# A change to a kernel

A Trainium2 kernel in raw Bass. Each change is traced through the code before it is run; then its result is given, and at the end why.

## The inputs

From the reference program:

~~~python
D_MODEL = 1024
BATCH = 1
SEQ = 256
DEPTH = 1
DEC_BATCH = 1
DEC_SEQ = 512
PAST_LEN = 128
HEAD_DIM = 64
N_Q_HEADS = 8
N_KV_HEADS = 2
GQA_GROUP = N_Q_HEADS // N_KV_HEADS
ATTN_WIDTH = N_Q_HEADS * HEAD_DIM
KV_WIDTH = N_KV_HEADS * HEAD_DIM
WINDOW = 128
BLOCK = 128
ROPE_DIM = HEAD_DIM // 4
ROPE_THETA = 500000.0
HYENA_WIDTH = D_MODEL // 2
HYENA_ORDER = 2
SHORT_CONV = 3
FILTER_EMB = 33
FILTER_HIDDEN = 64
N_DIRS = 2
FILTER_OUT = N_DIRS * HYENA_ORDER * HYENA_WIDTH
DECAY_PCT_SHORT = 0.3
DECAY_PCT_LONG = 1.5
DECAY_TARGET = 1e-2
DECAY_SHIFT = 0.05
D_FF = 4 * D_MODEL
NORM_EPS = 1e-6
Q_END = ATTN_WIDTH
K_END = Q_END + KV_WIDTH
V_END = K_END + KV_WIDTH
HY_END = V_END + (HYENA_ORDER + 1) * HYENA_WIDTH
IN_PROJ_WIDTH = HY_END + 2 * D_MODEL
NEG_INF = -1e30
kernel_name = 'hybrid_swa_hyena_adaln_encoder'
~~~

The reference program's inputs, by name, type and shape:

~~~text
x_prompt: float32 [1, 256, 1024]
x_sample: float32 [1, 512, 1024]
c_prompt: float32 [1, 1024]
c_sample: float32 [1, 1024]
w_ada: float32 [1, 1024, 6144]
b_ada: float32 [1, 6144]
norm1_g: float32 [1, 1024]
w_in: float32 [1, 1024, 4352]
attn_sink: float32 [1, 8]
conv_w: float32 [1, 3, 1536]
conv_b: float32 [1, 1536]
filt_w1: float32 [1, 33, 64]
filt_b1: float32 [1, 64]
filt_freq1: float32 [1, 64]
filt_w2: float32 [1, 64, 64]
filt_b2: float32 [1, 64]
filt_freq2: float32 [1, 64]
filt_w3: float32 [1, 64, 2048]
hyena_bias: float32 [1, 2, 512]
w_attn_o: float32 [1, 512, 1024]
w_hyena_o: float32 [1, 512, 1024]
w_out: float32 [1, 1024, 1024]
norm2_g: float32 [1, 1024]
w_up: float32 [1, 1024, 4096]
w_down: float32 [1, 4096, 1024]
w_ada_final: float32 [1024, 2048]
b_ada_final: float32 [2048]
final_g: float32 [1024]
~~~

## The kernel

This version passes the check below. Parts that the changes do not touch are left out, as marked.

~~~python
from contextlib import ExitStack
import concourse.bass as bass
from concourse import mybir
F32 = mybir.dt.float32
F32R = mybir.dt.float32r
ALU = mybir.AluOpType
ACT = mybir.ActivationFunctionType
P = 128
D = 1024
KD = D // P
TS, TP = 512, 256
T = TS + TP
NTB = T // P
GROUPS = ((0, TS), (TS, TP))
# ... lines 15 to 27 left out
TWO_PI_B = 0.0019350051879882812
TWO_PI_C = 2 * PI - TWO_PI_A - TWO_PI_B
# ... lines 30 to 46 stand in the diff
for _n in range(len(ATT)):
    STAGES[T_HY + 1 + _n].append(("scores", _n))
VALUES_AT = {T_HY + 3 + _n: _n for _n in range(len(ATT))}
for _n in range(len(STEPS)):
    STAGES[T_GATE + 1 + 2 * _n].insert(1 if _n == 0 else 0, ("turn", _n))
# ... lines 52 to 68 stand in the diff
    return first, last - first + 1, P * (first - qb + 1)
def program(nc, a, out_T):
    with ExitStack() as ctx:
        def sem(name):
            return ctx.enter_context(nc.semaphore(name))
        def region(*layouts):
# ... lines 75 to 83 left out
            got = []
            for layout in layouts[:-1]:
                with ExitStack() as e:
                    got.append([e.enter_context(nc.sbuf_tensor(*t)) for t in layout])
            got.append([ctx.enter_context(nc.sbuf_tensor(*t)) for t in layouts[-1]])
            return got
        def sb(name, shape, dt=F32):
            return ctx.enter_context(nc.sbuf_tensor(name, shape, dt))
        raw = [sb(f"w_raw{i}", [P, KD, P]) for i in range(2)]
        whi = [sb(f"w_hi{i}", [P, KD, P], F32R) for i in range(2)]
# ... lines 94 to 100 stand in the diff
         (cos, sin, rt, vtmp, S, PT, _, mask, rot),
         (_, rawF, rawFp),
         (gst, tabFp_hi, tabIp, tabFp_lo, tabI, tabF_hi, tabF_lo, spec, cm), (hid,)) = region(
            [("n0_h", [P, 2, T], F32), ("filt_arg", [P, T], F32), ("filt_h1", [64, T], F32), ("filt_h2_hilo", [P, T], F32R),
             ("filt_zh", [P, T], F32), ("filt_red", [P, T], F32), ("filt_turn", [P, T], F32),
# ... lines 106 to 117 left out
        (cb, ring, junk), (eo, eoT_hi, Y, yeo, yfull), (xT,) = region(
            [("c_rows", [P, 2, D], F32), ("dot_ring", [P, 3, D], F32), ("dot_out", [P, D], F32)],
            [("hy_fold", [P, 1024], F32), ("hy_foldT_hi", [P, 1024], F32R), ("hy_prod", [P, 4, 2, 256], F32),
             ("hy_halves", [P, 1024], F32), ("hy_y", [P, 1024], F32)],
            [("xT", [P, KD, T], F32)])
        ((xT0, mraw), (taps, fout, fE_a, fE_b, w3h), (w3s, _, w3), (xv, qk, V), (_, eoT_lo), (_, gin),
         (_, ring2, junk2, cb2), (_, wX), (tmp, sqB, accB, tnB, hfB, yT, _)) = region(
# ... lines 125 to 134 left out
            [("ev_tmp", [P, 3, T], F32), ("n_sq", [P, T], F32), ("n_acc", [P, T], F32),
             ("n_t", [P, 2, T], F32), ("n_h", [P, 2, T], F32), ("y", [P, KD, T], F32),
             ("r4_rest", [P, T], F32)])
        NB = [(None, accA, None, hfA), (sqB, accB, tnB, hfB), (sqB, accB, tnB, hfB)]
        ident = sb("ident", [P, P])
        ones = sb("ones", [P, P])
# ... lines 141 to 146 stand in the diff
        asc = sb("norm_scale", [P, 3, KD, 2])
        fE = [fE_a, fE_b]
        sc1 = sb("scale1_sum", [P, KD, 2])
        fw12 = sb("filt_w12", [64, 64 + P])
        sink = sb("sink", [P, 8])
# ... lines 152 to 159 left out
        acc_ps = ctx.enter_context(nc.psum_tensor("acc_ps", [P, 2, 1024], F32))
        wk = ctx.enter_context(nc.psum_tensor("wk", [P, 2048], F32))
        c_d = nc.dram_tensor("c_spill", [16, P], F32).ap()
        gate_d = nc.dram_tensor("gate_spill", [P, 16 * T], F32).ap().rearrange("p (i n) -> p i n", n=T)
        spec_d = [nc.dram_tensor(f"spec{g}", [2, 2, P, (4, 2)[g] * 512], F32).ap() for g in range(2)]
        landed = [sem(f"w_landed{i}") for i in range(2)]
        hi_done, lo_done = sem("w_hi_done"), sem("w_lo_done")
        acc_ready = sem("acc_ready")
        acc_free = [sem(f"acc_free{i}") for i in range(2)]
# ... lines 169 to 177 stand in the diff
        ld_gate = [sem(f"ld_gate{i}") for i in range(2)]
# ... lines 179 to 185 stand in the diff
        f_stored = [sem(f"f_stored{i}") for i in range(4)]
        asc_done = sem("asc_done")
        m_sum, m_out, sqrt_set = sem("mod_sum"), sem("mod_out"), sem("sqrt_set")
        n_sq, n_acc, n_ps, n_std, n_rstd, n_spread, n_t, n_hf, n_hi, n_lo = (
            sem(n) for n in ("n_sq", "n_acc", "n_ps", "n_std", "n_rstd", "n_spread", "n_t", "n_hf", "n_hi", "n_lo"))
        cv_mid, cv_part = sem("cv_mid"), sem("cv_part")
        rot_ready, rope_step, rope_done = sem("rot_ready"), sem("rope_step"), sem("rope_done")
        v_turned, v_rows = sem("v_turned"), sem("v_rows_done")
        fold_done, turn_ready, turn_copied = sem("fold_done"), sem("turn_ready"), sem("turn_copied")
        fwd_ready, cross_step, prod_done = sem("fwd_ready"), sem("cross_step"), sem("prod_done")
        inv_ready, inv_copied, y_done, y_step, z_done = (
            sem(n) for n in ("inv_ready", "inv_copied", "y_done", "y_step", "z_done"))
        s_ready, s_max, s_neg, s_sd, s_es, s_exp, s_den, s_rden, s_norm = (
            sem(n) for n in ("s_ready", "s_max", "s_neg", "s_sd", "s_es", "s_exp", "s_den", "s_rden", "s_norm"))
        p_ready, p_copied, o_ready, o_copied = (sem(n) for n in ("p_ready", "p_copied", "o_ready", "o_copied"))
        sp_hi, sp_lo = sem("sp_hi"), sem("sp_lo")
        f_step, rope_mul = sem("f_step"), sem("rope_mul")
        mg_done, mg_hi, mg_lo = sem("mg_done"), sem("mg_hi"), sem("mg_lo")
        up_sq, hid_hi, hid_lo = sem("up_sq"), sem("hid_hi"), sem("hid_lo")
        y_act, y_dve, stored, stored_p = (sem(n) for n in ("y_act", "y_dve", "stored", "stored_p"))
# ... lines 206 to 212 left out
        w_adaP, w_adaT = a["w_ada_rows"], a["w_ada_cols"]
# ... lines 214 to 253 left out
        def acc(s):
            return acc_ps[:, s].rearrange("p (h n) -> p h n", n=512)[:, :, 0:HALF]
        def acc_piece(s, a, b):
            a, b = (a + 512 - HALF, b + 512 - HALF) if a >= HALF else (a, b)
            return acc_ps[:, s, a:b]
        def halves(row):
            return row.rearrange("p (h n) -> p h n", n=HALF)
        def fu_col(f):
            return 1024 * (f % 2)
        def flat(t):
            return t[:].rearrange("p k n -> p (k n)")
        def spec_out(e):
# ... lines 266 to 278 left out
        def mod_load(q, p):
            if p >= MRING:
                q.wait_ge(m_used, 2 * (p - MRING) + 2)
            g, i = divmod(p, 4)
            q.dma_start(mraw[:, 2 * (p % MRING):2 * (p % MRING) + 2], w_adaP[g, :, 2 * i:2 * i + 2]).then_inc(ld_mod[p], 16)
# ... lines 284 to 286 left out
        def _(sp):
# ... lines 288 to 293 left out
            sp.dma_start(vT[:], a["vec"]).then_inc(ld_vec, 16)
            mod_load(sp, 0)
# ... lines 296 to 307 stand in the diff
                sp.dma_start(dst[:], a[name]).then_inc(ld_rope, 16)
            sp.wait_ge(n_hi, KD)
# ... lines 310 to 312 left out
            for t in range(T_MERGE):
# ... lines 314 to 322 left out
                if t >= 21 and t % 2 and n < len(STEPS):
# ... lines 324 to 333 left out
                    for pq in range(2):
                        src = spec_d[g][rr, pq].rearrange("p (b n) -> p b n", b=4)
                        if g == 0:
                            src = src[:, :, P * ct0:P * ct0 + 256]
                        sp.dma_start(spec[:, pq], src).then_inc(ld_spec, 16)
# ... lines 339 to 370 left out
        def _(pool):
            pool.memset(ones[:], 1.0).then_inc(ones_set, 1)
            pool.memset(epsc[:], EPS).then_inc(ones_set, 1)
            mod_load(pool, 1)
# ... lines 375 to 404 stand in the diff
                    pool.wait_ge(f_free, f + 1)
                    dst = spec_d[g][r, pq].rearrange("p (s k n) -> p s k n", s=2, n=512)[:, :, kt, :]
                    pool.dma_start(dst, spec_out(e)).then_inc(f_stored[e % 4], 16)
# ... lines 408 to 414 stand in the diff
                g, ct0, nct = UNITS[u]
                c0, L = GROUPS[g]
                src = xv[:, 8 + ct0:8 + ct0 + nct, c0:c0 + L]
                back = src[:, :, ::-1]
                e4 = eo[:].rearrange("p (c e n) -> p c e n", e=2, n=L // 2)
                if n == 0:
                    for s in range(2):
                        pool.wait_ge(acc_free[s], T_GATE // 2)
                    pool.wait_ge(dot_done, 2 * DOTS_OUT)
# ... lines 424 to 430 left out
            def unfold(n):
                u, r = STEPS[n]
                g, ct0, nct = UNITS[u]
                L = GROUPS[g][1]
# ... lines 435 to 452 left out
            with pool.Fori(0, (DOTS - DOTS_OUT) // 2) as i:
                for s in range(2):
                    pool.wait_ge(dot_done, 2 * DOTS_OUT - 2 + 4 * i + 2 * s)
                    pool.dma_start(ring2[:, s], w_adaT[bass.ds(2 * i + s + DOTS_OUT, 1)].rearrange("o p n -> p (o n)"))\
                        .then_inc(ld_dot[s], 16)
# ... lines 458 to 462 left out
        def _(pe):
# ... lines 464 to 469 left out
            def gemm(t, src, parts=None, k_waits=(), between=None):
# ... lines 471 to 485 left out
                mm.then_inc(acc_ready, 1)
            def mod_row(g, k):
# ... lines 488 to 506 stand in the diff
                pe.matmul(wk[0:16, 1536:1536 + P], cact[:], ident[:], start=True, stop=True).then_inc(c_turned, 1)
            def norm_sum(q, h=0):
# ... lines 509 to 525 left out
            def side_k(s, h, k, src):
                for i, (w, x) in enumerate(((whi[s], 0), (whi[s], 1), (wlo[s], 0))):
                    mm = pe.matmul(acc_ps[:, s, 512 * h:512 * h + HALF], w[:, k, :], src[:, x, k, HALF * h:HALF * h + HALF],
                                   start=(k == 0 and i == 0), stop=(k == KD - 1 and i == 2))
                return mm
            def filt_mlp(layer):
                for c0, L in GROUPS:
# ... lines 533 to 539 stand in the diff
                c0, L = GROUPS[g]
                n_e = 2 - g
                if f == 0:
                    pe.wait_ge(z_lo, 1)
# ... lines 544 to 566 left out
                mm.then_inc(f_ready, 1)
            def first(s, k):
# ... lines 569 to 575 stand in the diff
                if k == KD - 1:
                    mm.then_inc(acc_ready, 1)
            pe.wait_ge(ld_ident, 16)
            turn_c()
            for k in range(KD):
                mod_row(0, k)
# ... lines 582 to 620 stand in the diff
                    pe.wait_ge(ld_rope, 16 * 4)
# ... lines 622 to 640 left out
            def scores(n):
                qb, kv = ATT[n]
                first, nk, _ = att_keys(qb)
# ... lines 644 to 656 left out
            def values(n):
                first, nk, _ = att_keys(ATT[n][0])
# ... lines 659 to 723 left out
            def between(t):
                slots = {1: 0, 3: 1, 4: 2, 5: 3, 6: 4}
# ... lines 726 to 731 stand in the diff
            def values_between(t):
# ... lines 733 to 837 left out
        def _(act_e):
# ... lines 839 to 841 left out
            act_e.dma_start(sink[:], a["attn_sink"].partition_broadcast(P)).then_inc(ld_sink, 16)
            def split_w(t, s=None, count=None, to=None, used=None):
                s = t % 2 if s is None else s
                act_e.wait_ge(landed[s], landed_at[t] if count is None else count)
                if used is not None:
                    act_e.wait_ge(acc_ready, used)
                elif count is not None or t >= 2:
                    act_e.wait_ge(acc_ready, uses_to(t - 2))
                act_e.activation(whi[s][:] if to is None else to[0], raw[s][:], ACT.Copy).then_inc(hi_done, 1)
# ... lines 851 to 868 left out
            def norm_std(q, h=0):
                act_e.wait_ge(n_ps, 1 if q == 0 else 2 * q + h)
                c = 0 if q == 0 else 1024
                b = slice(0, NTB) if q == 0 else slice(blocks(h)[0], blocks(h)[-1] + 1)
# ... lines 873 to 881 stand in the diff
                    last = act_e.activation(hfA[:, k % 2, c0:c0 + L], xT0[:, k, c0:c0 + L], ACT.Identity,
                                            bias=modT[:, SH1 + k, g:g + 1], scale=asc[:, 0, k, g:g + 1])
                last.then_inc(n_hf, 1)
            def norm_hi(k):
                act_e.wait_ge(n_hf, k + 1)
                act_e.activation(act[:, 0, k, :], hfA[:, k % 2, :], ACT.Copy).then_inc(n_hi, 1)
            def norm2_out(h, k):
# ... lines 889 to 892 left out
                act_e.activation(hfB[:, k % 2, half(h)], tnB[:, k % 2, half(h)], ACT.Identity,
                                 bias=modT[:, SH2 + k, h:h + 1], scale=asc[:, 1, k, h:h + 1]).then_inc(n_hf, 1)
                act_e.wait_ge(n_hf, KD + e + 1)
                act_e.activation(act[:, 0, k, half(h)], hfB[:, k % 2, half(h)], ACT.Copy).then_inc(n_hi, 1)
            def y_half(h, k):
                act_e.wait_ge(n_t, 3 * KD + KD * h + k + 1)
                act_e.activation(yT[:, k, half(h)], yT[:, k, half(h)], ACT.Identity,
                                 bias=modT[:, SHF + k, h:h + 1], scale=asc[:, 2, k, h:h + 1]).then_inc(y_act, 1)
            act_e.wait_ge(ld_vec, 16)
            act_e.activation(csig[:], vT[:, V_C:V_C + 16], ACT.Sigmoid).then_inc(csig_done, 1)
            act_e.wait_ge(ones_set, 2)
            act_e.activation(rs[:, 0:1], epsc[:], ACT.Sqrt).then_inc(sqrt_set, 1)
            act_e.wait_ge(c_turned, 1)
# ... lines 906 to 935 stand in the diff
                act_e.wait_ge(f_arg, 2)
                act_e.activation(zh[:], fb[:], ACT.Sin).then_inc(f_sin, 1)
                act_e.wait_ge(f_sin, 2)
                act_e.activation(zst[:], zh[:], ACT.Copy).then_inc(z_hi, 1)
            specs = []
            def filt_even(f):
# ... lines 942 to 946 left out
                act_e.activation(fE[len(specs) % 2][:], wk[:, fu_col(f):fu_col(f) + 512], ACT.Copy).then_inc(f_even, 1)
# ... lines 948 to 956 left out
            def turned_out(n):
                nk = att_keys(ATT[n][0])[1]
                for kb in range(nk):
                    c = bank("turned", n, kb)
                    act_e.wait_ge(p_ready, p_first[n] + kb + 1)
                    act_e.activation(PT[:, n % 2, kb, :], wk[:, c:c + 512], ACT.Copy).then_inc(p_copied, 1)
            def values_out(n):
# ... lines 964 to 967 left out
                act_e.activation(qk[h, 0:NJ, P * qb:P * qb + P], wk[h, c:c + 512].rearrange("p (j n) -> p j n", j=NJ),
                                 ACT.Copy).then_inc(o_copied, 1)
            def turn_out(n):
                for e in range(2):
# ... lines 972 to 975 left out
                    act_e.activation(eoT_hi[:, 512 * e:512 * e + 512], wk[:, c:c + 512], ACT.Copy).then_inc(turn_copied, 1)
            def tables_hi():
                act_e.wait_ge(o_copied, len(ATT))
                act_e.wait_ge(ld_fwd, 32)
                act_e.activation(tabF_hi[:], rawF[:], ACT.Copy).then_inc(tab_hi, 1)
                act_e.activation(tabFp_hi[:], rawFp[:], ACT.Copy).then_inc(tab_hi, 1)
            def inverse_out(n):
                for h in range(2):
# ... lines 984 to 987 left out
                    act_e.activation(yeo[:, 512 * h:512 * h + 512], wk[:, c:c + 512], ACT.Copy).then_inc(inv_copied, 1)
            def split_out(k):
                src = qk[:, k, :] if k < 4 else xv[:, 4 + k, :]
                act_e.activation(act[:, 0, k, :], src, ACT.Copy).then_inc(sp_hi, 1)
            run = {"scores": expo, "turned": lambda n: None, "turn": turn_out, "inverse": inverse_out,
                   "forward": lambda n: None}
            for t in range(T_MERGE):
                s = t % 2
                act_e.wait_ge(acc_ready, t + 1)
                if t == T_MERGE - 1:
                    act_e.wait_ge(o_copied, len(ATT))
                    for k in range(2):
# ... lines 1000 to 1006 stand in the diff
                    act_e.wait_ge(f_free, len(FU))
                    for i in range(4):
                        act_e.wait_ge(f_stored[i], 16 * 3)
                if t < T_V:
                    act_e.activation(halves(qk[:, t, :]), src, ACT.Copy).then_inc(acc_free[s], 1)
                elif t == T_V:
                    act_e.activation(halves(vtmp[:]), src, ACT.Copy).then_inc(acc_free[s], 1)
                elif t < T_GATE:
                    m = t - T_HY
                    act_e.activation(halves(xv[:, m, :]), src, ACT.Identity, bias=vT[:, V_CB + m:V_CB + m + 1],
                                     scale=vT[:, V_CW + 12 + m:V_CW + 13 + m]).then_inc(cv_mid, 1)
                else:
# ... lines 1019 to 1021 left out
                    act_e.activation(halves(gst[:, i % 2, :]), src, ACT.Sigmoid).then_inc(acc_free[s], 1)
                if t == T_HY:
                    act_e.wait_ge(v_turned, 1)
                    act_e.activation(V[:].rearrange("p b n -> p (b n)"), wk[:, 0:T], ACT.Copy).then_inc(v_rows, 1)
# ... lines 1026 to 1055 left out
            for m in range(KD):
                act_e.wait_ge(mg_done, m + 1)
                act_e.activation(hid[:, 0, m, :], tmp[:, 2, :] if m % 2 else sqB[:], ACT.Copy).then_inc(mg_hi, 1)
# ... lines 1059 to 1061 left out
            for u, (h, m) in enumerate(OUT_ORDER):
# ... lines 1063 to 1068 left out
                act_e.wait_ge(acc_free[u % 2], A_OUT // 2 + u // 2 + 1)
                square_half(1, u, h, m)
# ... lines 1071 to 1077 stand in the diff
            norm2_out(0, 6)
            norm2_out(0, 7)
            for k in range(KD):
                norm2_out(1, k)
            def up(c):
                with act_e.Fori(0, KD // 2) as i:
                    for s in range(2):
# ... lines 1085 to 1090 left out
                        act_e.activation(hid[:, 0, bass.ds(i * 2 + s, 1), :].rearrange("p o n -> p (o n)"),
                                         hfB[:, s, :], ACT.Copy).then_inc(hid_hi, 1)
            with act_e.Fori(0, NCH - 1) as c:
                up(c)
                with act_e.Fori(0, KD // 2) as i:
# ... lines 1096 to 1102 stand in the diff
                    split_w(t, u % 2, 16 * (landed_base + (t - T_MLP) // 2 + 1), to=w_last(u + 2),
                            used=A_MLP + 16 * (NCH - 1) + KD + u)
# ... lines 1105 to 1117 left out
        def _(dve):
            def split_w(t, s=None, count=None, to=None):
                s = t % 2 if s is None else s
                dve.wait_ge(landed[s], landed_at[t] if count is None else count)
                dve.wait_ge(hi_done, t + 1)
                hi, lo = (whi[s][:], wlo[s][:]) if to is None else to
                dve.tensor_tensor(lo, raw[s][:], hi, ALU.subtract).then_inc(lo_done, 1)
# ... lines 1125 to 1129 left out
            def norm_acc(k):
                dve.wait_ge(n_sq, k + 1)
                if k == 0:
                    dve.tensor_copy(accA[:], sqA[:, 0]).then_inc(n_acc, 1)
                else:
                    dve.wait_ge(n_acc, k)
                    dve.tensor_tensor(accA[:], accA[:], sqA[:, k % 2], ALU.add).then_inc(n_acc, 1)
            def acc_half(q, u, h):
                base = KD + 16 * (q - 1)
                dve.wait_ge(n_sq, base + u + 1)
                src = sqB[:, half(h)] if u % 2 == 0 else tnB[:, 1, half(h)]
# ... lines 1141 to 1149 left out
            def norm_scale(q):
                for g in range(2):
                    v = (V_N1, V_N2, V_NF)[q]
                    sc = (SC1, SC2, SCF)[q]
                    dve.scalar_tensor_tensor(asc[:, q, :, g], modT[:, sc:sc + KD, g], 1.0, vT[:, v:v + KD],
                                             ALU.add, ALU.mult).then_inc(asc_done, 1)
            def norm_t(k):
                if k == 0:
                    dve.wait_ge(n_spread, 1)
                dve.tensor_tensor(xT0[:, k], xT0[:, k], wk[:, 0:T], ALU.mult).then_inc(n_t, 1)
            def norm_lo(k):
                dve.wait_ge(n_hi, k + 1)
                dve.tensor_tensor(act[:, 1, k, :], hfA[:, k % 2], act[:, 0, k, :], ALU.subtract).then_inc(n_lo, 1)
            def t_half(q, h, k):
# ... lines 1164 to 1170 left out
                dve.tensor_tensor(dst, xT[:, k, half(h)], wk[:, half(h)], ALU.mult).then_inc(n_t, 1)
# ... lines 1172 to 1174 left out
            def y_half(k):
                dve.wait_ge(n_t, 4 * KD + k + 1)
# ... lines 1177 to 1211 stand in the diff
                    dve.tensor_tensor_reduce(junk[:], ring[:, i], cb[:, g], 1.0, vT[:, V_BA + mt:V_BA + mt + 1],
                                             ALU.mult, ALU.add, modT[:, mt, g:g + 1]).then_inc(dot_done, 1)
            def chain(ins):
                steps[0] += 1
                ins.then_inc(f_step, 1)
# ... lines 1217 to 1231 stand in the diff
            def arg_turns(layer):
                h = slice(0, P if layer else 64)
                chain(dve.tensor_scalar(fk[h], fa[h], 0.5 / PI, MAGIC, ALU.mult, ALU.add))
                chain(dve.tensor_scalar(fk[h], fk[h], MAGIC, None, ALU.subtract))
            def arg_rest(layer):
                h = slice(0, P if layer else 64)
                if layer == 1:
                    dve.wait_ge(f_sin, 1)
# ... lines 1240 to 1278 stand in the diff
                dve.tensor_tensor(w3[:, 0:1024], w3[:, 0:1024], w3[:, 1024:2048], ALU.subtract).then_inc(w3_sum, 1)
            def w3_low():
                for i, src in enumerate((w3s[:], w3[:, 0:1024])):
                    dve.wait_ge(w3_sum, i + 1)
                    dve.wait_ge(w3_hi, i + 1)
                    dve.tensor_tensor(w3l[:, i], src, w3h[:, i], ALU.subtract).then_inc(w3_lo, 1)
            def filt_out(f):
# ... lines 1286 to 1289 left out
                if kind == 0:
# ... lines 1291 to 1295 left out
                    dve.tensor_tensor(taps[:, p, m0:m0 + 2, :].rearrange("p m n -> p (m n)"),
                                      wk[:, fu_col(f):fu_col(f) + 1024], d[:, 2 * q:2 * q + 2, :].rearrange("p m n -> p (m n)"),
                                      ALU.mult).then_inc(f_free, 1)
# ... lines 1299 to 1326 left out
            def rope(j):
                dve.wait_ge(rot_ready, j + 1)
                if j >= 1:
                    dve.wait_ge(rope_done, j)
                dve.tensor_tensor(rt[:], wk[:, 0:T], sin[:], ALU.mult).then_inc(rope_step, 1)
                dve.tensor_tensor(qk[:, j, :], qk[:, j, :], cos[:], ALU.mult).then_inc(rope_mul, 1)
                dve.wait_ge(rope_step, j + 1)
                dve.wait_ge(rope_mul, j + 1)
                dve.tensor_tensor(qk[:, j, :], qk[:, j, :], rt[:], ALU.add).then_inc(rope_done, 1)
# ... lines 1336 to 1362 left out
            def products(n):
                dve.wait_ge(ld_spec, 32 * (n + 1))
                dve.wait_ge(tab_lo, 2)
                for b in range(4):
# ... lines 1367 to 1372 left out
                    src = wk[:, c:c + 512].rearrange("p (d n) -> p d n", d=2)
# ... lines 1374 to 1389 left out
            def combine(n):
                u, r = STEPS[n]
                g, ct0, nct = UNITS[u]
                c0, L = GROUPS[g]
                full = yfull[:].rearrange("p (c n) -> p c n", n=L)
                dve.wait_ge(y_done, n + 1)
                for ct in range(nct):
                    hb = V_HB + 4 * r + ct0 + ct
                    dve.scalar_tensor_tensor(full[:, ct, :], xv[:, 8 + ct0 + ct, c0:c0 + L], vT[:, hb:hb + 1],
                                             full[:, ct, :], ALU.mult, ALU.add).then_inc(y_step, 1)
                    steps_y[0] += 1
                dve.wait_ge(y_step, steps_y[0])
                dve.tensor_tensor(xv[:, 8 + ct0:8 + ct0 + nct, c0:c0 + L], full,
                                  xv[:, 4 * r + ct0:4 * r + ct0 + nct, c0:c0 + L], ALU.mult).then_inc(z_done, 1)
# ... lines 1404 to 1409 left out
            def split_out(k):
                src = qk[:, k, :] if k < 4 else xv[:, 4 + k, :]
                dve.wait_ge(sp_hi, k + 1)
                dve.tensor_tensor(act[:, 1, k, :], src, act[:, 0, k, :], ALU.subtract).then_inc(sp_lo, 1)
            run = {"turned": lambda n: None, "turn": turn_low, "forward": products,
                   "inverse": combine}
            for t in range(T_MERGE):
# ... lines 1417 to 1422 left out
                    for k in range(4):
                        split_out(k)
# ... lines 1425 to 1438 stand in the diff
                    if f in DOT_BESIDE:
                        dot(DOT_BESIDE[f])
# ... lines 1441 to 1451 left out
            for m in range(KD):
# ... lines 1453 to 1462 left out
                dve.tensor_tensor(mg, tmp[:, 0, :], tmp[:, 1, :], ALU.add).then_inc(mg_done, 1)
# ... lines 1464 to 1572 left out
def tables():
# ... lines 1574 to 1594 left out
    for L in (TS, TP):
# ... lines 1596 to 1603 left out
    def rows(m):
        return m.reshape(-1, P, m.shape[1]).transpose(1, 0, 2)
    for L, n in ((TS, "s"), (TP, "p")):
# ... lines 1607 to 1632 left out
def laid_out(inputs):
# ... lines 1634 to 1640 left out
    x = np.concatenate([np.asarray(inputs["x_sample"])[0], np.asarray(inputs["x_prompt"])[0]], axis=0)
    h["x_T"] = x.T.reshape(KD, P, T).transpose(1, 0, 2)
    c = np.stack([np.asarray(inputs["c_sample"])[0].reshape(KD, P), np.asarray(inputs["c_prompt"])[0].reshape(KD, P)])
# ... lines 1644 to 1650 stand in the diff
    w12[:, 64:128] = w2
    w12[:, 128:] = w2
# ... lines 1653 to 1661 stand in the diff
    w_m = np.concatenate([w_ao, np.asarray(inputs["w_hyena_o"])[0]], axis=0)
    h["w_pre"] = np.concatenate([tiles(q), tiles(w_in[:, 2 * NJ * HD:]), tiles(w_m), tiles(np.asarray(inputs["w_out"])[0])])
    h["w_up"] = tiles(np.asarray(inputs["w_up"])[0])
    down = np.asarray(inputs["w_down"])[0].reshape(NCH, D, D)
# ... lines 1666 to 1683 left out
~~~

## The check

Each version is built for the chip and then run in the instruction-level simulator with its race detector on. The run must end, and the outputs must be finite and agree with the reference within bounds. A version can fail by a data race, a semaphore race, a deadlock, NaN or inf, wrong values, a read of memory that it has not written, or a refusal by the build. The simulator fills memory that was never written with NaN and refuses most reads of bytes that still belong to an earlier tile.

## Change 1, to the kernel above

~~~diff
--- before.py
+++ after.py
@@ -30,17 +30,16 @@
 MAGIC = 12582912.0
 T_Q, T_K, T_V, T_HY, T_GATE, T_MERGE, T_OUT, T_MLP = 0, 4, 5, 6, 18, 34, 42, 54
 A_MERGE, A_OUT, A_MLP = 34, 50, 66
-DOTS = 52
-DOT0 = 12
-SDOT = 4
+DOTS = 48
+DOT0 = 16
 SH1, SC1, G1, SH2, SC2, G2, SHF, SCF = (8 * i for i in range(8))
 T_FILT = 3
-V_C, V_N1, V_N2, V_NF, V_HB, V_BA, V_CB, V_CW, V_F, V_N = 0, 16, 24, 32, 40, 48, 112, 124, 160, 164
+V_C, V_N1, V_N2, V_NF, V_HB, V_BA, V_CB, V_CW, V_F, V_SEL, V_N = 0, 16, 24, 32, 40, 48, 112, 124, 160, 164, 166
 UNITS = ((0, 0, 2), (0, 2, 2), (1, 0, 4))
 STEPS = [(u, r) for r in range(2) for u in range(3)]
 ATT = [(qb, kv) for qb in range(NTB) for kv in range(2)]
-MODS = ((SH1, 0), (SC1, 0), (SH1, 4))
-MRING = 5
+MODS = 4
+MRING = 7
 STAGES = {t: [] for t in range(T_MERGE)}
 for _n in range(len(ATT)):
     STAGES[T_HY + 2 + _n].append(("turned", _n))
@@ -52,17 +51,17 @@
     STAGES[T_GATE + 2 + 2 * _n].append(("forward", _n))
     STAGES[T_GATE + 3 + 2 * _n].append(("inverse", _n))
 DOTS_AT = {t: [] for t in range(T_MLP)}
-DOT_BESIDE = {f: SDOT + n for n, f in enumerate((4, 5, 6, 7, 12, 13, 14, 15, 20, 21, 22, 23))}
+DOT_BESIDE = {f: n for n, f in enumerate((4, 5, 6, 7, 12, 13, 14, 15, 20, 21, 22, 23))}
 for _n, _t in enumerate((8, 9, 10, 10, 11, 11, 12, 12, 13, 13, 14, 15)):
-    DOTS_AT[_t].append(SDOT + 12 + _n)
-DOTS_OUT = SDOT + 24
+    DOTS_AT[_t].append(12 + _n)
+DOTS_OUT = 24
 OUT_ORDER = [(0, m) for m in range(KD)] + [(1, m) for m in (6, 7, 4, 5, 0, 1, 2, 3)]
 OUT_SLOT = (0, 1, 0, 1, 2, 3, 0, 1)
 OUT_SLOT2 = (0, 1, 2, 3)
 DOWN_ORDER = [(h, m) for h in range(2) for m in range(KD)]
 Y_DVE = (2, 5)
 NORM_AT = {9: (0,), 10: (1,), 11: (2,), 12: (3,), 13: (4,), 14: (5,)}
-LATE_DOT = [len([n for n in range(DOTS_OUT - SDOT) if n % 3 == s]) for s in range(2)]
+LATE_DOT = [len([n for n in range(DOTS_OUT) if n % 3 == s]) for s in range(2)]
 def att_keys(qb):
     lo, hi = (0, 4) if qb < 4 else (4, 6)
     first, last = max(qb - 1, lo), min(qb + 1, hi - 1)
@@ -94,7 +93,7 @@
         wlo = [sb(f"w_lo{i}", [P, KD, P], F32R) for i in range(2)]
         (sqA, accA, _, crow, mrow), (wA,), (act,) = region(
             [("n0_sq", [P, 2, T], F32), ("n0_acc", [P, T], F32), ("act_gap", [P, 11 * T - P], F32), ("c_turned", [16, P], F32),
-             ("mod_rows", [2, 2 * T], F32)],
+             ("mod_rows", [64, 2 * T], F32)],
             [("w_down_hilo", [P, 6, 2, KD, P], F32R)],
             [("act_hilo", [P, 2, KD, T], F32R)])
         ((hfA, fa, h1, zst, zh, fb, fk, ftab, dec, dec_p, ftab_p), (_, w3l),
@@ -141,6 +140,7 @@
         vT = sb("vecT", [P, V_N])
         csig = sb("c_sig", [P, 16])
         cact = sb("c_act", [P, 16])
+        cpad = sb("c_padded", [P, KD, 32])
         ba1 = sb("b_scale1", [P, KD])
         dacc = sb("dot_sum", [P, 2])
         modT = sb("modT", [P, 64, 2])
@@ -169,9 +169,8 @@
         ld_vec, ld_ident, ld_sink, ld_z, ld_filt, ld_w3, ld_filt2, ld_rope, ld_tab, ld_x2 = (
             sem(n) for n in ("ld_vec", "ld_ident", "ld_sink", "ld_z", "ld_filt", "ld_w3", "ld_filt2", "ld_rope", "ld_tab", "ld_xback"))
         ld_x = [sem(f"ld_x{i}") for i in range(4)]
-        ld_mod = [sem(f"ld_mod{i}") for i in range(4 * len(MODS))]
+        ld_mod = [sem(f"ld_mod{i}") for i in range(4 * MODS)]
         m_rows, m_turned = sem("mod_rows_done"), sem("mod_turned")
-        ld_scale = [sem(f"ld_scale{i}") for i in range(3)]
         ld_dot = [sem(f"ld_dot{i}") for i in range(3)]
         c_turned, c_row, c_saved, ld_c, ld_c2 = (sem(n) for n in ("c_turned", "c_row", "c_saved", "ld_c", "ld_c2"))
         ld_spec, ld_fwd, tab_hi, tab_lo, turn_lo = (sem(n) for n in ("ld_spec", "ld_fwd", "tab_hi", "tab_lo", "turn_lo"))
@@ -179,7 +178,7 @@
         gate_stored = [sem(f"gate_stored{i}") for i in range(2)]
         m_used, late_done, dot_done = sem("mod_used"), sem("late_done"), sem("dot_done")
         ones_set = sem("ones_set")
-        csig_done, cact_done, ba1_done = (sem(n) for n in ("csig", "cact", "ba1"))
+        csig_done, cact_done, cpad_done, ba1_done = (sem(n) for n in ("csig", "cact", "cpad", "ba1"))
         fm_ready, f_arg, f_sin = sem("fm_ready"), sem("f_arg"), sem("f_sin")
         w3_sum, w3_hi, w3_lo, z_hi, z_lo = (sem(n) for n in ("w3_sum", "w3_hi", "w3_lo", "z_hi", "z_lo"))
         f_ready, f_free, f_even = sem("f_ready"), sem("f_free"), sem("f_even")
@@ -296,12 +295,10 @@
             mod_load(sp, 2)
             x_load(sp, 0)
             x_load(sp, 2)
-            mod_load(sp, 4)
-            mod_load(sp, 6)
             weights(0)
             weights(1)
-            mod_load(sp, 8)
-            mod_load(sp, 10)
+            for p in range(6, 4 * MODS, 2):
+                mod_load(sp, p)
             weights(2)
             weights(3)
             for dst, name in ((rot, "t_rot"), (mask, "t_mask")):
@@ -375,30 +372,23 @@
             mod_load(pool, 3)
             x_load(pool, 1)
             x_load(pool, 3)
-            mod_load(pool, 5)
-            mod_load(pool, 7)
-            pool.wait_ge(c_saved, 16)
-            pool.dma_start(cb[:].rearrange("p g n -> p (g n)"), c_d.rearrange("r n -> (r n)").partition_broadcast(P)).then_inc(ld_c, 16)
-            pool.dma_start(ring[:, 0], w_adaT[0]).then_inc(ld_scale[0], 16)
-            mod_load(pool, 9)
-            mod_load(pool, 11)
-            for n in range(1, 3):
-                pool.dma_start(ring[:, n], w_adaT[n]).then_inc(ld_scale[n], 16)
-            pool.wait_ge(dot_done, 2)
-            pool.dma_start(ring[:, 0], w_adaT[3]).then_inc(ld_scale[0], 16)
-            pool.wait_ge(m_used, 2 * KD)
+            mod_load(pool, 4)
+            for p in range(5, 4 * MODS, 2):
+                mod_load(pool, p)
+            pool.wait_ge(m_used, KD * MODS)
             pool.dma_start(w3[:], a["filt_w3"]).then_inc(ld_w3, 16)
-            pool.wait_ge(m_used, 3 * KD - 4)
             pool.dma_start(dec[:], a["t_decay_s"]).then_inc(ld_filt2, 16)
             pool.dma_start(ftab[:], a["t_filt_s"]).then_inc(ld_filt2, 16)
             pool.dma_start(dec_p[:], a["t_decay_p"]).then_inc(ld_filt2, 16)
             pool.dma_start(ftab_p[:], a["t_filt_p"]).then_inc(ld_filt2, 16)
+            pool.wait_ge(c_saved, 16)
+            pool.dma_start(cb[:].rearrange("p g n -> p (g n)"), c_d.rearrange("r n -> (r n)").partition_broadcast(P)).then_inc(ld_c, 16)
             def dot_load(n):
-                pool.wait_ge(dot_done, max(2 * (n - 2), 2 * SDOT))
-                i = (n - SDOT) % 3
-                pool.dma_start(ring[:, i], w_adaT[n]).then_inc(ld_dot[i], 16)
+                if n >= 3:
+                    pool.wait_ge(dot_done, 2 * (n - 2))
+                pool.dma_start(ring[:, n % 3], w_adaT[n]).then_inc(ld_dot[n % 3], 16)
             e = 0
-            for n in range(SDOT, SDOT + 3):
+            for n in range(3):
                 dot_load(n)
             for f, (g, r, kind, pq, kt) in enumerate(FU):
                 if kind == 1:
@@ -408,7 +398,7 @@
                     e += 1
                 if f in DOT_BESIDE:
                     dot_load(DOT_BESIDE[f] + 3)
-            for n in range(SDOT + 15, DOTS_OUT):
+            for n in range(15, DOTS_OUT):
                 dot_load(n)
             def fold(n):
                 u, r = STEPS[n]
@@ -488,19 +478,21 @@
                 p = 4 * g + k // 2
                 if k % 2 == 0:
                     pe.wait_ge(ld_mod[p], 16)
+                if (g, k) == (0, 0):
+                    pe.wait_ge(cpad_done, 2)
+                if (g, k) == (1, 0):
+                    pe.wait_ge(c_row, 1)
                 if k == 0 and g >= 2:
                     pe.wait_ge(m_rows, g - 1)
-                o = acc_ps[0:2, 1, 512:1024] if g == 1 else wk[0:2, 1024:1536]
-                pe.matmul(o, cact[:, k:k + KD + 1:KD], mraw[:, 2 * (p % MRING) + k % 2, :],
-                          start=(k == 0), stop=(k == KD - 1)).then_inc(m_used, 1)
+                q, c = 32 * (k % 2), 1024 + 512 * (g % 2)
+                pe.matmul(wk[q:q + 32, c:c + 512], cpad[:, k, :], mraw[:, 2 * (p % MRING) + k % 2, :],
+                          start=(k < 2), stop=(k >= KD - 2)).then_inc(m_used, 1)
             def mod_turn(g):
                 pe.wait_ge(m_rows, g + 1)
-                if g:
-                    pe.wait_ge(m_out, g)
                 for j in range(4):
-                    c = 512 * (g % 2) + P * j
-                    mm = pe.matmul(wk[:, 1536 + 2 * j:1538 + 2 * j], mrow[0:2, c:c + P], ident[0:2, 0:2],
-                                   start=True, stop=True)
+                    c = 512 * (g % 3) + P * j
+                    o = T + 8 * g + 2 * j
+                    mm = pe.matmul(wk[:, o:o + 2], mrow[:, c:c + P], vT[0:64, V_SEL:V_SEL + 2], start=True, stop=True)
                 mm.then_inc(m_turned, 1)
             def turn_c():
                 pe.wait_ge(cact_done, 1)
@@ -533,7 +525,7 @@
                     if layer == 0:
                         mm = pe.matmul(acc_ps[0:64, 0, c0:c0 + L], fw12[0:33, 0:64], zh[0:33, c0:c0 + L], start=True, stop=True)
                     else:
-                        mm = pe.matmul(acc_ps[:, 1, c0:c0 + L], fw12[:, 64:64 + P], h1[:, c0:c0 + L], start=True, stop=True)
+                        mm = pe.matmul(wk[:, 1024 + c0:1024 + c0 + L], fw12[:, 64:64 + P], h1[:, c0:c0 + L], start=True, stop=True)
                 mm.then_inc(fm_ready, 1)
             def filt_unit(f):
                 g, r, kind, p, q = FU[f]
@@ -569,7 +561,8 @@
                 if k == 0:
                     pe.wait_ge(hi_done, s + 1)
                     pe.wait_ge(lo_done, s + 1)
-                    pe.wait_ge(f_step, (1, 7)[s])
+                    if s == 0:
+                        pe.wait_ge(f_step, 1)
                 pe.wait_ge(n_hi, k + 1)
                 pe.wait_ge(n_lo, k + 1)
                 mm = gemm_k(s, s, k, k, act, k == 0, k == KD - 1)
@@ -582,39 +575,28 @@
             pe.wait_ge(ld_filt, 16)
             pe.wait_ge(ld_z, 16)
             filt_mlp(0)
-            mod_row(1, 0)
-            mod_row(1, 1)
+            mod_turn(0)
             pe.wait_ge(ones_set, 2)
             norm_sum(0)
-            mod_row(1, 2)
-            mod_row(1, 3)
-            pe.wait_ge(c_row, 1)
-            mod_turn(0)
             norm_spread(0)
-            for k in range(4, KD):
+            for k in range(KD):
                 mod_row(1, k)
-            mod_row(2, 0)
+            first(0, 0)
             mod_turn(1)
-            pe.wait_ge(f_sin, 1)
-            filt_mlp(1)
-            for k in range(1, 6):
+            first(1, 0)
+            for k in range(KD):
                 mod_row(2, k)
-            first(0, 0)
-            mod_row(2, 6)
             first(0, 1)
-            mod_row(2, 7)
-            first(1, 0)
+            mod_turn(2)
+            first(1, 1)
+            for k in range(KD):
+                mod_row(3, k)
             first(0, 2)
-            first(1, 1)
-            mod_turn(2)
-            first(0, 3)
+            mod_turn(3)
             first(1, 2)
-            first(1, 3)
-            for k in range(4, KD + 1):
-                if k < KD:
-                    first(0, k)
-                if k >= 5:
-                    first(1, k - 1)
+            for k in range(3, KD):
+                first(0, k)
+                first(1, k)
             def rope_turn(j):
                 pe.wait_ge(acc_free[(T_Q + j) % 2], (T_Q + j) // 2 + 1)
                 if j == 0:
@@ -726,6 +708,9 @@
                 def after(k):
                     if k == 0 and 2 <= t <= T_HY:
                         rope_turn(t - 2)
+                    if (t, k) == (2, 1):
+                        pe.wait_ge(f_sin, 1)
+                        filt_mlp(1)
                     if k in slots and slots[k] < fu_of[t] - 1:
                         filt_unit(fu_first[t] + slots[k])
                 return after
@@ -873,9 +858,7 @@
                 act_e.activation(rs[:, b], wk[:, c + b.start:c + b.stop], ACT.Sqrt, bias=epsc[:, 0:1], scale=1.0 / D).then_inc(n_std, 1)
             def norm_h(k):
                 act_e.wait_ge(n_t, k + 1)
-                act_e.wait_ge(m_out, 3 if k >= 4 else 2)
-                if k >= 4:
-                    act_e.wait_ge(asc_done, k - 3)
+                act_e.wait_ge(m_out, 2 * (k // 2) + 2)
                 if k >= 2:
                     act_e.wait_ge(n_lo, k - 1)
                 for g, (c0, L) in enumerate(GROUPS):
@@ -906,30 +889,27 @@
             act_e.activation(crow[0:16], wk[0:16, 1536:1536 + P], ACT.Copy).then_inc(c_row, 1)
             act_e.wait_ge(c_row, 1)
             act_e.dma_start(c_d, crow[0:16]).then_inc(c_saved, 16)
+            def mod_rows(g):
+                act_e.wait_ge(m_used, KD * g + KD)
+                if g == 3:
+                    act_e.wait_ge(m_turned, 1)
+                c = 1024 + 512 * (g % 2)
+                act_e.activation(mrow[:, 512 * (g % 3):512 * (g % 3) + 512], wk[0:64, c:c + 512], ACT.Copy).then_inc(m_rows, 1)
+            mod_rows(0)
             for k in range(KD):
                 square(k)
-            def mod_rows(g):
-                act_e.wait_ge(m_used, KD * g + KD)
-                if g >= 2:
-                    act_e.wait_ge(m_turned, g - 1)
-                src = acc_ps[0:2, 1, 512:1024] if g == 1 else wk[0:2, 1024:1536]
-                c = 512 * (g % 2)
-                act_e.activation(mrow[0:2, c:c + 512], src, ACT.Copy).then_inc(m_rows, 1)
-            mod_rows(0)
+            split_w(0)
             act_e.wait_ge(sqrt_set, 1)
             norm_std(0)
-            split_w(0)
+            split_w(1)
+            for k in range(KD):
+                norm_h(k)
+                norm_hi(k)
+                if k % 2 == 0 and k < 6:
+                    mod_rows(k // 2 + 1)
             act_e.wait_ge(f_arg, 1)
             act_e.activation(h1[:], fb[0:64, :], ACT.Sin).then_inc(f_sin, 1)
-            mod_rows(1)
-            split_w(1)
-            for k in range(KD):
-                if k == 3:
-                    mod_rows(2)
-                norm_h(k)
-                norm_hi(k)
             def filt_start():
-                act_e.wait_ge(dot_done, 2 * SDOT)
                 for i, src in enumerate((w3s[:], w3[:, 0:1024])):
                     act_e.wait_ge(w3_sum, i + 1)
                     act_e.activation(w3h[:, i], src, ACT.Copy).then_inc(w3_hi, 1)
@@ -1000,7 +980,7 @@
                         split_out(k)
                 src = acc(s)
                 if t == 0:
-                    act_e.wait_ge(m_used, KD * len(MODS))
+                    act_e.wait_ge(m_used, KD * MODS)
                 if t == 3:
                     act_e.wait_ge(w3_lo, 2)
                 if t == T_HY:
@@ -1071,7 +1051,7 @@
                 if u == KD:
                     act_e.wait_ge(sqrt_set, 2)
                     norm_std(1, 0)
-                    act_e.wait_ge(asc_done, SDOT + 2)
+                    act_e.wait_ge(asc_done, 2)
                 for k in NORM_AT.get(u, ()):
                     norm2_out(0, k)
             norm_std(1, 1)
@@ -1096,7 +1076,7 @@
                     for s in range(2):
                         split_w(T_MLP + KD + 2 + c * 16 + i * 2 + s, s, (landed_base + 6 + c * 8 + i) * 16)
             up(NCH - 1)
-            act_e.wait_ge(asc_done, SDOT + 4)
+            act_e.wait_ge(asc_done, 4)
             for u, (h, m) in enumerate(DOWN_ORDER):
                 if u < KD - 2:
                     t = T_MLP + 16 * (NCH - 1) + KD + u + 2
@@ -1177,35 +1157,21 @@
                 dve.tensor_scalar(yT[:, k, half(1)], yT[:, k, half(1)], asc[:, 2, k, 1:2],
                                   modT[:, SHF + k, 1:2], ALU.mult, ALU.add).then_inc(y_dve, 1)
             def mod_out(g):
-                mt, k = MODS[g]
+                k = 2 * g
                 dve.wait_ge(m_turned, g + 1)
-                got = wk[:, 1536:1544].rearrange("p (k n) -> p k n", n=2)
-                if mt == SH1:
-                    b = vT[:, V_BA + mt + k:V_BA + mt + k + 4].rearrange("p (k o) -> p k o", o=1)
-                    dve.tensor_tensor(modT[:, mt + k:mt + k + 4, :], got, b.broadcast_to([P, 4, 2]), ALU.add).then_inc(m_out, 1)
-                    return
-                b = ba1[:, k:k + 4].rearrange("p (k o) -> p k o", o=1)
-                n1 = vT[:, V_N1 + k:V_N1 + k + 4].rearrange("p (k o) -> p k o", o=1)
-                dve.tensor_tensor(sc1[:, k:k + 4], got, b.broadcast_to([P, 4, 2]), ALU.add).then_inc(m_sum, 1)
-                dve.wait_ge(m_sum, 1)
-                dve.tensor_tensor(asc[:, 0, k:k + 4, :], sc1[:, k:k + 4], n1.broadcast_to([P, 4, 2]), ALU.mult).then_inc(m_out, 1)
-            def scale_in(n):
-                k = SDOT + n
-                dve.wait_ge(ld_scale[n % 3], 16 * (n // 3 + 1))
+                got = wk[:, T + 8 * g:T + 8 * g + 8].rearrange("p (k n) -> p k n", n=2)
+                b, b1, n1 = (v.rearrange("p (k o) -> p k o", o=1).broadcast_to([P, 2, 2])
+                             for v in (vT[:, V_BA + SH1 + k:V_BA + SH1 + k + 2], ba1[:, k:k + 2], vT[:, V_N1 + k:V_N1 + k + 2]))
+                dve.tensor_tensor(sc1[:, k:k + 2], got[:, 2:4], b1, ALU.add).then_inc(m_sum, 1)
+                dve.tensor_tensor(modT[:, SH1 + k:SH1 + k + 2, :], got[:, 0:2], b, ALU.add).then_inc(m_out, 1)
+                dve.wait_ge(m_sum, g + 1)
+                dve.tensor_tensor(asc[:, 0, k:k + 2, :], sc1[:, k:k + 2], n1, ALU.mult).then_inc(m_out, 1)
+            def dot(n):
+                mt = DOT0 + n
+                i = n % 3
+                dve.wait_ge(ld_dot[i], 16 * (n // 3 + 1))
                 if n == 0:
                     dve.wait_ge(ld_c, 16)
-                for g in range(2):
-                    if n + g:
-                        dve.wait_ge(dot_done, 2 * n + g)
-                    dve.tensor_tensor_reduce(junk[:], ring[:, n % 3], cb[:, g], 1.0, ba1[:, k:k + 1],
-                                             ALU.mult, ALU.add, sc1[:, k, g:g + 1]).then_inc(dot_done, 1)
-                dve.wait_ge(dot_done, 2 * n + 2)
-                dve.tensor_scalar(asc[:, 0, k, :], sc1[:, k, :], vT[:, V_N1 + k:V_N1 + k + 1], None,
-                                  ALU.mult).then_inc(asc_done, 1)
-            def dot(n):
-                mt = DOT0 + n
-                i = (n - SDOT) % 3
-                dve.wait_ge(ld_dot[i], 16 * ((n - SDOT) // 3 + 1))
                 for g in range(2):
                     if n + g:
                         dve.wait_ge(dot_done, 2 * n + g)
@@ -1217,15 +1183,20 @@
                 dve.wait_ge(f_step, steps[0])
             steps = [0]
             dve.memset(dacc[:], 0.0).then_inc(late_done, 1)
+            dve.memset(cpad[:], 0.0).then_inc(cpad_done, 1)
             dve.wait_ge(ld_vec, 16)
             dve.tensor_scalar(ba1[:], vT[:, V_BA + SC1:V_BA + SC1 + KD], 1.0, None, ALU.add).then_inc(ba1_done, 1)
             dve.wait_ge(csig_done, 1)
             dve.tensor_tensor(cact[:], csig[:], vT[:, V_C:V_C + 16], ALU.mult).then_inc(cact_done, 1)
+            dve.wait_ge(cpad_done, 1)
+            dve.tensor_tensor(cpad[:, :, 0:2], csig[:].rearrange("p (g k) -> p k g", g=2),
+                              vT[:, V_C:V_C + 16].rearrange("p (g k) -> p k g", g=2), ALU.mult).then_inc(cpad_done, 1)
             def arg_first(layer):
                 h = slice(0, P if layer else 64)
                 dve.wait_ge(fm_ready, layer + 1)
                 steps[0] += 1
-                ins = dve.tensor_scalar(fa[h], acc_ps[h, layer, 0:T], vT[h, V_F + 2 * layer:V_F + 2 * layer + 1],
+                src = wk[:, 1024:1024 + T] if layer else acc_ps[h, 0, 0:T]
+                ins = dve.tensor_scalar(fa[h], src, vT[h, V_F + 2 * layer:V_F + 2 * layer + 1],
                                         vT[h, V_F + 2 * layer + 1:V_F + 2 * layer + 2], ALU.add, ALU.mult)
                 ins.then_inc(f_step, 1)
                 dve.wait_ge(f_step, steps[0])
@@ -1240,39 +1211,35 @@
                 for part, src in ((TWO_PI_A, fa), (TWO_PI_B, fb), (TWO_PI_C, fb)):
                     chain(dve.scalar_tensor_tensor(fb[h], fk[h], -part, src[h], ALU.mult, ALU.add))
                 dve.tensor_scalar(fb[h], fb[h], 3.1415925, -3.1415925, ALU.min, ALU.max).then_inc(f_arg, 1)
-            for k in range(6):
+            for k in range(KD):
                 norm_acc(k)
             arg_first(0)
-            norm_acc(6)
-            norm_acc(7)
-            arg_turns(0)
             norm_rstd(0)
-            arg_rest(0)
             dve.wait_ge(ba1_done, 1)
-            for k in range(4):
-                norm_t(k)
             mod_out(0)
             split_w(0)
-            scale_in(0)
+            norm_t(0)
+            norm_t(1)
+            split_w(1)
+            norm_lo(0)
+            norm_t(2)
             mod_out(1)
-            split_w(1)
-            arg_first(1)
-            norm_lo(0)
+            norm_lo(1)
+            norm_t(3)
+            norm_lo(2)
             norm_t(4)
-            norm_lo(1)
-            norm_t(5)
-            scale_in(1)
-            norm_lo(2)
             norm_lo(3)
             mod_out(2)
-            scale_in(2)
+            norm_t(5)
             norm_t(6)
             norm_lo(4)
-            scale_in(3)
+            arg_turns(0)
             norm_lo(5)
+            mod_out(3)
             norm_t(7)
             norm_lo(6)
             norm_lo(7)
+            arg_rest(0)
             def w3_pair():
                 dve.wait_ge(ld_w3, 16)
                 dve.tensor_tensor(w3s[:], w3[:, 0:1024], w3[:, 1024:2048], ALU.add).then_inc(w3_sum, 1)
@@ -1425,14 +1392,14 @@
                 split_w(t + 2)
                 if t == 0:
                     w3_pair()
+                if t == 1:
+                    arg_first(1)
                     arg_turns(1)
-                if t == 1:
                     arg_rest(1)
-                    rope(0)
+                    w3_low()
                     dve.wait_ge(z_hi, 1)
                     dve.tensor_tensor(zst[64:P, :], zh[64:P, :], zst[64:P, :], ALU.subtract).then_inc(z_lo, 1)
-                    dve.wait_ge(z_lo, 1)
-                    w3_low()
+                    rope(0)
                 if 2 <= t <= T_V:
                     rope(t - 1)
                 for f in range(fu_first[t + 1], fu_first[t + 1] + (fu_of[t + 1] if t + 1 < T_MERGE else 0)):
@@ -1644,7 +1611,8 @@
     h["vec"] = cols(c, *(inputs[n] for n in ("norm1_g", "norm2_g", "final_g", "hyena_bias", "b_ada", "b_ada_final",
                                              "conv_b", "conv_w")))
     fv = [np.asarray(inputs[n]).reshape(-1) for n in ("filt_b1", "filt_freq1", "filt_b2", "filt_freq2")]
-    h["vec"] = np.concatenate([h["vec"], np.stack([np.concatenate([v, v]) for v in fv], 1)], axis=1)
+    sel = np.tile(np.eye(32, 2, dtype=h["vec"].dtype), (P // 32, 1))
+    h["vec"] = np.concatenate([h["vec"], np.stack([np.concatenate([v, v]) for v in fv], 1), sel], axis=1)
     w1, w2, w3 = (np.asarray(inputs[n])[0] for n in ("filt_w1", "filt_w2", "filt_w3"))
     w12 = np.zeros((64, 64 + P), w1.dtype)
     w12[:33, :64] = w1
@@ -1653,9 +1621,9 @@
     h["filt_w12"] = w12
     h["filt_w3"] = np.concatenate([w3, w3], axis=0)
     ada = np.concatenate([np.asarray(inputs["w_ada"])[0], np.asarray(inputs["w_ada_final"])], axis=1)
-    early = ada[:, P * (SC1 + 4):P * (SC1 + KD)]
-    h["w_ada_rows"] = np.stack([ada[:, P * (mt + k):P * (mt + k + 4)].reshape(KD, P, 512).transpose(1, 0, 2) for mt, k in MODS])
-    h["w_ada_cols"] = np.concatenate([early, ada[:, 2 * KD * P:]], axis=1).T.reshape(DOTS, P, D)
+    rows = [np.concatenate([ada[:, P * (m + 2 * g):P * (m + 2 * g + 2)] for m in (SH1, SC1)], axis=1) for g in range(MODS)]
+    h["w_ada_rows"] = np.stack([r.reshape(KD, P, 512).transpose(1, 0, 2) for r in rows])
+    h["w_ada_cols"] = ada[:, P * DOT0:].T.reshape(DOTS, P, D)
     w_in = np.asarray(inputs["w_in"])[0]
     q = w_in[:, :2 * NJ * HD].reshape(D, 2, NJ, HD).transpose(0, 2, 1, 3).reshape(D, 2 * NJ * HD)
     w_ao = np.asarray(inputs["w_attn_o"])[0].reshape(2, NJ, HD, D).transpose(1, 0, 2, 3).reshape(2 * NJ * HD, D)
~~~

### Trace

1. Hunks in order.
- Constants: `DOTS` 48, `DOT0` 16, `SDOT` gone, `V_SEL` 164, `V_N` 166, `MODS` 4, `MRING` 7; the dot schedules shift down by 4.
- `mrow` grows to [64, 2T]; `cpad` [P, 8, 32] and `cpad_done` are new; `ld_scale` is removed and `ld_mod` becomes 16 semaphores.
- SP: mod loads from p = 6 in steps of 2. Pool: odd loads after p = 4, then w3, the tables, then the `c_saved` wait and the `cb` load.
- PE: `mod_row` writes wk quadrants 0 and 1 of banks 2 and 3; `mod_turn` writes wk columns 768 to 799; `filt_mlp(1)` moves to wk 1024:1792; the opening order is new.
- ACT: `mod_rows` reads [0:64], and the `m_out` waits and order change. DVE: `cpad`, a new `mod_out`, no `scale_in`, a new order, `arg_first(1)` at t = 1.
- Host: `sel`, the row blocks and the columns are rebuilt.

2. Is the padded product right? `cpad` is zeroed (`cpad_done` 1), DVE waits for 1, then fills columns 0:2 (2). PE waits for 2. Even k accumulates on partitions 0..31 and odd k on 32..63, with `start=(k < 2)` and `stop=(k >= KD - 2)`. The Trainium skill's PSUM page clears written-bits per bank and quadrant, so the k=1 start does not clear the even group. Rows 2..31 and 34..63 are zero products. `sel` has ones at rows 0 and 32 for column 0, and at 1 and 33 for column 1, so the turn sums both halves. Values close.

3. Do the row banks get reused safely? g=0 and g=2 use bank 2, and g=1 and g=3 use bank 3. g=1 waits for `c_row` 1 after the turned c was read from 1536. g=2 waits for `m_rows` 1 and g=3 for 2. `mrow` slots are 0, 1, 2, 0, and slot 0's rewrite waits for `m_turned` 1. These are ordered.

4. Does the opening deadlock? `norm_h(0)` needs `m_out` 2 from `mod_out(0)`, whose turn waits only for `mod_rows(0)`. `norm_h(2)` needs 4: `mod_turn(1)` follows `first(0,0)` and ACT's `mod_rows(1)` follows `norm_hi(0)`. `norm_h(4)` needs 6: `mod_turn(2)` follows `first(0,1)` and `mod_rows(2)` follows `norm_hi(2)`. `norm_h(6)` needs 8: `mod_turn(3)` follows `first(0,2)` and `mod_rows(3)` follows `norm_hi(4)`; `mod_row(3)` follows `first(1,1)`. No cycle there.

5. Does the load ring stall? p = 7 waits for `m_used` 2, p = 13 for 14, p = 15 for 18. PE consumes in order, and each parity is issued in order except 4 moving to pool. The shape of `mraw` is in an omitted line, so its size cannot be checked here.

6. Where do `crow` and `mrow` lie relative to `act`? The first layout is 2T + T + (11T - P) = 14T - 128 elements, then `crow` [16, P] at 14T-128..14T, then `mrow` at 14T..16T. `act` is [2, 8, T], so x=1, k=5 is 13T..14T, and k=6, 7 are 14T..16T. `mrow` is under `norm_lo(6)` and `norm_lo(7)`. Both come after `mod_out(3)`, which waits for `m_turned` 4, so all turns have finished reading. That part closes.

7. `crow` is under `act[0:16, 1, 5, 640:768]`, which `norm_lo(5)` writes on DVE. Its reader is `act_e.dma_start(c_d, crow[0:16]).then_inc(c_saved, 16)`. What orders the DMA's read before `norm_lo(5)`? Formerly pool waited for `c_saved`, loaded `cb` with `ld_c`, and DVE waited for `ld_c` in `scale_in(0)`, ahead of `norm_lo(0)`. That wait left with `scale_in`.
Now `ld_c` is awaited only in `dot(0)`, a `DOT_BESIDE` item in the stage loop, after all `norm_lo` calls. `norm_lo(5)` waits only for `n_hi` 6, an ACT increment; ACT issued the DMA but does not wait for `c_saved` in its printed lines.
Could pool pass the order on through an earlier wait? Its `c_saved` wait stands after `m_used` 32 and five loads. The printed DVE sequence up to `norm_lo(5)` waits for none of them; `m_turned`, `n_hi` and `landed` do not come from work after it. Issue of a DMA is not its completion; the DMA page makes the full semaphore count the evidence. So the read of `crow` and the write by `norm_lo(5)` are unordered: a finding on SBUF.

8. The new turn columns, T + 8g, are 768..799, which is bank 1 of `wk`. `norm_spread(0)` fills the row that `norm_t` reads as `wk[:, 0:T]`, columns 0..767, banks 0 and 1. Can a turn meet a `norm_t`? PE passes `first(0,0)` once `n_lo` is 1, then `mod_turn(1)` waits for `m_rows` 2. DVE after `norm_lo(0)` goes straight to `norm_t(2)`, which has no wait. Nothing orders `norm_t(2)`'s read of bank 1 with `mod_turn(1)`'s write of 776..783. The bytes are disjoint, but the PSUM page says any two engines in one bank and quadrant collide, at disjoint columns too.

9. The same question for `mod_out(0)`: it reads 768..775 after `norm_rstd(0)` and `m_turned` 1, while `norm_spread(0)` writes 512..767 on PE once the rstd is available. `mod_out(0)` does not wait for `n_spread`; only `norm_t(0)` does. Both start from the same event, so the PE write and the DVE read of bank 1 are also unordered. Formerly the turns lay in bank 3, apart from the spread.

10. Remaining places. `filt_mlp(1)` at t = 2 writes banks 2 and 3 after `mod_turn(3)` had `m_rows` 4, so ACT's row reads are over. DVE reaches `arg_first(1)` after `split_w(3)`, so PE's t = 2 is not held by it. `rope(0)` follows `z_lo`, and the PE stage t = 2 does not need `rope_done`. `w3_low` waits for `w3_hi`, whose ACT call site is left out. Host columns `ada[:, 2048:]` give 48 blocks, matching `DOTS`; `asc_done` now counts two per later norm, matching 2 and 4.

11. Weighing: values and progress look sound. Two kinds of unordered access remain: spread and turns sharing PSUM bank 1 between PE and DVE, met first, and the `crow` DMA read against `norm_lo(5)`. The second overlaps in bytes and does not depend on how bank sharing is judged. Its escape would be an unseen wait on `c_saved`, or on `ld_c`, whose load follows it. The forecast is a data race.

Verdict before the run: it fails with a data race (chance of passing: 10 in 100).

### Result

The version failed with a data race.

~~~text
PsumBankConflict: PSUM bank conflict (core 0): PE WRITE(wk) and the earlier DVE READ(wk) both use PSUM bank 5, partitions 0-31, and nothing orders them: the earlier instruction is DVE instruction #17 and engine PE is only synchronized with DVE instructions through #15.
Prior Instruction I-6601 : DVE TensorTensor out=[dt.float32@modT_set:[[128, 128], [1, 4]]] in=[dt.float32@wk_set+768:[[2048, 128], [1, 4]], dt.float32@vecT_set+48:[[166, 128], [1, 2], [0, 2]]] op=AluOpType.add  update:S[mod_out]++1
Current Instruction I-595 :  PE Matmult out=[dt.float32@wk_set+512:[[2048, 128], [1, 128]]] in=[dt.float32@ident_set:[[128, 128], [1, 128]], dt.float32@norm_rstd_set+4:[[6, 128], [0, 128]]] start_tensor_calc=True stop_tensor_calc=True tile_size=(128, 128) tile_position=(0, 0) 
~~~

## Trying a fix

Step 9: DVE #17 is `mod_out(0)` reading `wk_set+768`; PE writes `wk_set+512`, synchronized through #15. Putting each turn in its rows' bank separates it from `norm_t` too. Step 7's `crow` needs `c_saved`; `w3l` likely overlies `zh` and `fb`, so `w3_low` must follow `z_lo`.

~~~diff
--- before.py
+++ after.py
@@ -485,4 +485,5 @@
                 if k == 0 and g >= 2:
                     pe.wait_ge(m_rows, g - 1)
+                    pe.wait_ge(m_out, 2 * g - 2)
                 q, c = 32 * (k % 2), 1024 + 512 * (g % 2)
                 pe.matmul(wk[q:q + 32, c:c + 512], cpad[:, k, :], mraw[:, 2 * (p % MRING) + k % 2, :],
@@ -492,5 +493,5 @@
                 for j in range(4):
                     c = 512 * (g % 3) + P * j
-                    o = T + 8 * g + 2 * j
+                    o = 1024 + 512 * (g % 2) + 2 * j
                     mm = pe.matmul(wk[:, o:o + 2], mrow[:, c:c + P], vT[0:64, V_SEL:V_SEL + 2], start=True, stop=True)
                 mm.then_inc(m_turned, 1)
@@ -1160,5 +1161,6 @@
                 k = 2 * g
                 dve.wait_ge(m_turned, g + 1)
-                got = wk[:, T + 8 * g:T + 8 * g + 8].rearrange("p (k n) -> p k n", n=2)
+                o = 1024 + 512 * (g % 2)
+                got = wk[:, o:o + 8].rearrange("p (k n) -> p k n", n=2)
                 b, b1, n1 = (v.rearrange("p (k o) -> p k o", o=1).broadcast_to([P, 2, 2])
                              for v in (vT[:, V_BA + SH1 + k:V_BA + SH1 + k + 2], ba1[:, k:k + 2], vT[:, V_N1 + k:V_N1 + k + 2]))
@@ -1235,4 +1237,5 @@
             norm_lo(4)
             arg_turns(0)
+            dve.wait_ge(c_saved, 16)
             norm_lo(5)
             mod_out(3)
@@ -1397,7 +1400,8 @@
                     arg_turns(1)
                     arg_rest(1)
-                    w3_low()
                     dve.wait_ge(z_hi, 1)
                     dve.tensor_tensor(zst[64:P, :], zh[64:P, :], zst[64:P, :], ALU.subtract).then_inc(z_lo, 1)
+                    dve.wait_ge(z_lo, 1)
+                    w3_low()
                     rope(0)
                 if 2 <= t <= T_V:
~~~

Each turn follows `m_rows` for its rows, and the next rows in that bank wait for `m_out`, so PE, ACT and DVE take turns there. `mod_out(0)` needs nothing from `mod_row(2, 0)`, nor `mod_out(1)` from `mod_row(3, 0)`, so no cycle arises. `filt_mlp(1)` comes after all four. The `c_saved` wait closes the `crow` overlap. The main risk is another missing order in left-out lines, since four removed waits may have protected other buffers. Chance of passing: 72 in 100.

The patched version passed the check.

The pass bears out that the turns sharing bank 5 with the spread row, with nothing ordering the accesses, was the fault; waits between them would also have met the rule. The patch cures that fault and keeps the change; the patched version was not run on a chip. The `m_out` waits add no order: `first(1, 0)` and `first(1, 1)` already waited for `n_lo` 1 and 2. `norm_lo(5)` now waits for the `crow` DMA. The `w3_low` move guesses at left-out lines, and neither it nor the `c_saved` wait was tested alone. The count of four removed waits is too low: among others, change 1 removes `m_out` in `mod_turn`, `f_step` 7 in `first`, `asc_done` in `norm_h`, `dot_done` in `filt_start`, and `ld_scale` and `ld_c` in `scale_in`.

## Why change 1 failed

The rule is bank × quadrant, whatever the columns, from the Trainium skill's PSUM page. Before the change the turns went to `wk[:, 1536:1544]`, outside the banks of the spread row, so nothing had to order them against `norm_spread(0)` or `norm_t`. The same page reports an error status and mostly wrong reads on trn2 when such accesses coincide, so a run on a chip can end with that error and wrong values (not run).

For `crow` the rule is that issuing a DMA does not finish its read; the full count on its semaphore shows that it has finished. Before the change DVE had that through `ld_c` in `scale_in(0)`, since Pool loaded `cb` only after `c_saved`. The failing run did not reach that pair.

The trace in hindsight. Step 9 reached the pair that the message names. Step 8's pair, `mod_turn(1)` against `norm_t(2)`, follows from the code, but the run stopped before it. So does step 7's `crow` read against `norm_lo(5)`; the patched version orders it, and no run reported it. Step 10 passed over `w3_low()` moving ahead of the `z_lo` wait, which the patched version puts back; the sizes that would decide it are partly left out. Step 5 left the shape of `mraw` open, and step 10 the ACT call site of `w3_hi`.

To carry over. When small PSUM results move to free columns, list every other engine's access to that bank and quadrant and find the wait between each pair, even if no byte is shared. When a block is deleted, follow each wait it held to the buffers that the wait protected.
